# A change to a kernel

A Trainium2 kernel in Tile. Each change is traced through the code before it is run; then its result is given, and at the end why.

## The inputs

From the reference program:

~~~python
D_MODEL = 1024
BATCH = 1
SEQ = 512
DEPTH = 1
CHUNK = 64
Q_BLOCK = 128
EPS = 1e-6
ROPE_THETA = 10000.0
MLA_HEADS = 8
MLA_Q_RANK = 384
MLA_KV_RANK = 256
MLA_NOPE = 64
MLA_ROPE = 32
MLA_V = 64
GLA_HEADS = 4
GLA_DK = 64
GLA_DV = 128
GLA_GATE_RANK = 16
GLA_TAU = 16.0
N_BRANCH = 2
PEER_HEADS = 8
PEER_NKEYS = 128
PEER_HALF = 128
PEER_TOPK = 16
PEER_BLOCK = 128
PEER_EXPERTS = PEER_NKEYS * PEER_NKEYS
IN_SIZES = (MLA_Q_RANK, MLA_KV_RANK, MLA_ROPE, GLA_HEADS * GLA_DK, GLA_HEADS * GLA_DK, GLA_HEADS * GLA_DV, GLA_GATE_RANK, GLA_HEADS * GLA_DV, N_BRANCH * D_MODEL)
IN_WIDTH = sum(IN_SIZES)
kernel_name = 'hybrid_mla_gla_peer_block'
_drawn_inputs = setup_inputs
def setup_inputs(seed: int = 0) -> dict:
    key = jax.random.key(seed)
    ks = jax.random.split(key, 24)
    L, D = DEPTH, D_MODEL
    f32 = jnp.float32
    def nrm(k, shape, fan_in):
        return jax.random.normal(k, shape, f32) * (fan_in ** -0.5)
    def gain(k, shape):
        return 1.0 + 0.01 * jax.random.normal(k, shape, f32)
    x = jax.random.normal(ks[0], (BATCH, SEQ, D), f32)
    offset = jax.random.randint(ks[1], (BATCH, 1), 0, 4096, dtype=jnp.int32)
    positions = offset + jnp.arange(SEQ, dtype=jnp.int32)[None, :]
    return {
        'x': x,
        'positions': positions,
        'g_mix': gain(ks[2], (L, D)),
        'w_in': nrm(ks[3], (L, D, IN_WIDTH), D),
        'g_q_lat': gain(ks[4], (L, MLA_Q_RANK)),
        'w_qb': nrm(ks[5], (L, MLA_Q_RANK, MLA_HEADS * (MLA_NOPE + MLA_ROPE)), MLA_Q_RANK),
        'g_kv_lat': gain(ks[6], (L, MLA_KV_RANK)),
        'w_kvb': nrm(ks[7], (L, MLA_KV_RANK, MLA_HEADS * (MLA_NOPE + MLA_V)), MLA_KV_RANK),
        'w_a2': nrm(ks[8], (L, GLA_GATE_RANK, GLA_HEADS * GLA_DK), GLA_GATE_RANK),
        'b_a2': 0.1 * jax.random.normal(ks[9], (L, GLA_HEADS * GLA_DK), f32),
        'g_gla': gain(ks[10], (L, GLA_HEADS, GLA_DV)),
        'w_branch_a': nrm(ks[11], (L, MLA_HEADS * MLA_V, D), MLA_HEADS * MLA_V),
        'w_branch_b': nrm(ks[12], (L, GLA_HEADS * GLA_DV, D), GLA_HEADS * GLA_DV),
        'w_out': nrm(ks[13], (L, D, D), D),
        'g_ffn': gain(ks[14], (L, D)),
        'w_peer_q': nrm(ks[15], (L, D, PEER_HEADS * 2 * PEER_HALF), D),
        'peer_sub_keys': nrm(ks[16], (L, PEER_HEADS, 2, PEER_NKEYS, PEER_HALF), PEER_HALF),
        'peer_u': nrm(ks[17], (L, PEER_EXPERTS, D), D),
        'peer_v': nrm(ks[18], (L, PEER_EXPERTS, D), PEER_HEADS * PEER_TOPK),
        'g_final': gain(ks[19], (D,)),
    }
def setup_inputs(seed=0):
    import zlib
    import numpy as np
    out = dict(_drawn_inputs(seed))
    spreads = {}
    factors = {'g_mix': 7.426,
     'g_q_lat': 35.08,
     'g_kv_lat': 38.502,
     'b_a2': 3.729,
     'g_gla': 44.556,
     'g_ffn': 64.0,
     'g_final': 32.226}
    for name, (base, spread) in spreads.items():
        noise = np.random.default_rng([zlib.crc32(name.encode()), seed]).standard_normal(out[name].shape)
        drawn = base * np.exp(spread * noise) if base else spread * noise
        out[name] = jnp.asarray(drawn.astype(out[name].dtype))
    for name, factor in factors.items():
        out[name] = (out[name] * factor).astype(out[name].dtype)
    return out
~~~

## The kernel

This version passes the check below. Parts that the changes do not touch are left out, as marked.

~~~python
import math
from contextlib import ExitStack
import numpy as np
import concourse.bass as bass
import concourse.tile as tile
from concourse import mybir
from concourse._compat import with_exitstack
F32 = mybir.dt.float32
F32R = mybir.dt.float32r
BF = mybir.dt.bfloat16
F16 = mybir.dt.float16
I32 = mybir.dt.int32
U32 = mybir.dt.uint32
AF = mybir.ActivationFunctionType
OP = mybir.AluOpType
AX = mybir.AxisListType
PSUM = bass.MemoryType.PSUM
DRAM = bass.MemoryType.DRAM
D = 1024
T = 512
NC_D = D // 128
CHUNK = 64
EPS = 1e-6
QR, KVR, NOPE, ROPE, HV = 384, 256, 64, 32, 64
MH = 8
GH, GDK, GDV, GRANK, TAU = 4, 64, 128, 16, 16.0
PH, NK, TOPK = 8, 128, 16
NEG = -3.0e38
NA = 5
NF = 5
XAT = 120
VH, VL = 4, 3
CB = 4
VB = 4
PSH = ()
P15 = 8
AMID = (13, 15)
G1, GO = 0.125, 0.5
LEAD = 3000.0
GX, LAG = 3, 1
K1, K2 = (1, 3), (2, 7)
XB = 3
WB = 3
NGATE = 10
EARLY = list(range(16 - NGATE, 16))
FILL = (8, 1, 3)
FS, FV = (0, 0, 0, 0), (0, 2, 0, 2)
GT = 128
ND = T - GT
GC = 0.125
GBUF = 4
LEAVE = 8
BEFORE = 3
INV_FREQ = [float.fromhex(s) for s in (
# ... lines 55 to 58 left out
PAIRS = [TOPK // (a + 1) for a in range(TOPK)]
OFFS = [sum(PAIRS[:a]) for a in range(TOPK)]
NCAND = sum(PAIRS)
C_ID, C_IOTA = 0, 128
C_IND, C_INVF, C_SGN, C_STEP = 256, 258, 259, 260
C_GMIX, C_GQ, C_GKV, C_GGLA, C_GFFN = 276, 284, 287, 289, 293
NCONST = 301
def _consts():
    c = np.zeros((128, C_GMIX), np.float32)
    c[:, C_ID:C_ID + 128] = np.eye(128, dtype=np.float32)
    j = np.arange(128)
    c[:, C_IOTA:C_IOTA + 128] = j[None, :]
    c[:, C_IND] = j < CHUNK
    c[:, C_IND + 1] = j >= CHUNK
    c[:, C_INVF] = np.array(INV_FREQ, np.float32)[j % 16]
    c[:, C_SGN] = np.where(j % 32 < 16, -1.0, 1.0)
    c[:, C_STEP:C_STEP + TOPK] = [0] + PAIRS[:-1]
    return c
def _chunk_mask():
    j = np.arange(128)
    return ((j[:, None] > j[None, :]) & (j[:, None] // CHUNK == j[None, :] // CHUNK)).astype(np.float32)
def layout(x, positions, g_mix, w_in, g_q_lat, w_qb, g_kv_lat, w_kvb, w_a2, b_a2, g_gla, w_branch_a,
           w_branch_b, w_out, g_ffn, w_peer_q, peer_sub_keys, peer_u, peer_v, g_final):
    a = {}
    ct = np.ascontiguousarray
    def col(v):
        return ct(v.reshape(-1, 128).T)
# ... lines 86 to 104 left out
    kv = w_kvb[0].reshape(2, 128, MH, 128)
    a["wk"] = ct(kv[..., :64].reshape(2, 128, 4, 128).transpose(1, 2, 0, 3))
    a["wv"] = ct(kv[..., 64:].reshape(2, 128, 512).transpose(1, 0, 2))
    a["wa2"] = np.concatenate([w_a2[0], b_a2], axis=0)
    wa = w_branch_a[0].reshape(4, 128, 8, 128).transpose(2, 1, 0, 3)
    wb = w_branch_b[0].reshape(4, 128, 8, 128).transpose(2, 1, 0, 3)
    a["wab"] = ct(np.concatenate([wa, wb], axis=2))
    a["wo"] = ct(w_out[0].reshape(NC_D, 128, 8, 128).transpose(2, 1, 0, 3))
    a["wpq"] = ct(w_peer_q[0].reshape(NC_D, 128, 16, 128).transpose(2, 1, 0, 3))
    a["keys"] = ct(peer_sub_keys[0].reshape(16, 128, 128).transpose(2, 0, 1))
    a["u"] = ct(peer_u[0].reshape(128, 128, NC_D, 128).transpose(0, 3, 2, 1))
    a["uv"] = np.concatenate([peer_u[0], peer_v[0]], axis=1)
    a["v"] = ct(peer_v[0].reshape(128, 128, D))
    return a
def _free(x):
    n = 1
    for d in list(x.shape)[1:]:
        n *= d
    return n
class Metered:
    def __init__(self, engine, cost):
        self._engine, self._cost, self.ns = engine, cost, 0.0
    def __getattr__(self, name):
        f = getattr(self._engine, name)
        if not callable(f):
            return f
        def call(*args, **kw):
            self.ns += self._cost(name, args, kw)
            return f(*args, **kw)
        return call
def _dve_ns(name, args, kw):
    aps = [x for x in list(args) + list(kw.values()) if hasattr(x, "shape")]
    if not aps or name == "dma_start":
        return 0.0
    n = max(_free(x) for x in aps)
    short = all(x.dtype == F16 for x in aps if _free(x) == n)
    if name in ("tensor_tensor", "tensor_add") and short:
        n /= 2
    if name in ("tensor_scalar", "tensor_copy"):
        n /= 4 if short else 2
    return 110.0 + 1.13 * n
def _pe_ns(name, args, kw):
    if name == "transpose":
        return 112.0
    if name != "matmul":
        return 0.0
    out, w = args[0], args[1]
    n = _free(out)
    if w.dtype == F32:
        return 2 * max(112.0, n / 1.2 + 4)
    if w.dtype == F16:
        return n / 2.4 + 4.0
    return max(107.0, n / 2.4) + 13.0
@with_exitstack
def body(ctx, tc, a, out):
    nc = tc.nc
    pe, act, dve, pool, sp = (Metered(nc.tensor, _pe_ns), nc.scalar, Metered(nc.vector, _dve_ns), nc.gpsimd, nc.sync)
    ctx.enter_context(tc.manual_schedule())
    sb = ctx.enter_context(tc.tile_pool(name="sb", bufs=1))
    dr = ctx.enter_context(tc.tile_pool(name="dr", bufs=1, space=DRAM))
    ps = ctx.enter_context(tc.tile_pool(name="ps", bufs=1, space=PSUM))
    NT = T // 128
    cst = sb.tile([128, NCONST], F32, name="cst")
    ones = sb.tile([128, 128], F32, name="ones")
    ident = cst[:, C_ID:C_ID + 128]
    def cc(i, n=1):
        return cst[:, i:i + n]
    queue, raws, ready = [], {}, {}
    pos_of = {}
    state = {"loaded": 0, "split": 0}
    def want(key, src, n, view):
        pos_of[key] = len(queue)
        queue.append((key, src, n, view))
    def load_one():
        i = state["loaded"]
        if i < len(queue):
            raw = sb.tile([128, 1024], F32, name="raw", bufs=3)
            sp.dma_start(raw[:, :queue[i][2]], queue[i][1])
            raws[i] = raw
            state["loaded"] += 1
    half = []
    lo_home = [pool]
    def split_hi():
        i = state["split"]
        key, _, n, view = queue[i]
        raw = raws.pop(i)
        hi = sb.tile([128, 1024], F32R, name="whi", bufs=WB)
        lo = sb.tile([128, 1024], F32R, name="wlo", bufs=WB)
        act.activation(hi[:, :n], raw[:, :n], AF.Copy)
        half.append((key, n, view, raw, hi, lo))
        state["split"] += 1
    def split_lo(lo_eng=None):
        key, n, view, raw, hi, lo = half.pop(0)
        (lo_eng or lo_home[0]).tensor_tensor(lo[:, :n], raw[:, :n], hi[:, :n], op=OP.subtract)
        ready[key] = (view(hi[:, :n]), view(lo[:, :n]))
        load_one()
    def split_one(lo_eng=None):
        split_hi()
        split_lo(lo_eng)
    later = []
    def run(n=1000):
        for _ in range(n):
            if later:
                later.pop(0)()
    def weights(key):
        while half:
            split_lo()
        while state["split"] < min(pos_of[key] + 2, len(queue)):
            split_one()
        run(1)
        return ready.pop(key)
    def v8(x):
        return x.rearrange("p (c m) -> p c m", m=128)
    def w1(mt):
        want(("w1", mt), a["w1"][mt].rearrange("p c m -> p (c m)"), 1024, v8)
# ... lines 220 to 245 left out
    for e in range(len(AMID), 128):
        want(("u", e), a["u"][e].rearrange("p c m -> p (c m)"), 1024, v8)
    def mm3(out, w, x, first, last):
        pe.matmul(out, w[0], x[0], start=first, stop=False)
        pe.matmul(out, w[0], x[1], start=False, stop=False)
        pe.matmul(out, w[1], x[0], start=False, stop=last)
    def acc(out, ws, xs):
        n = len(ws)
        for i, (w, x) in enumerate(zip(ws, xs)):
            mm3(out, w, x, i == 0, i == n - 1)
    def pairs(hl, n):
        return [(hl[0][:, c], hl[1][:, c]) for c in range(n)]
    def pmm(name="pmm"):
        return ps.tile([128, T], F32, name=name, bufs=4 if name == "pmm" else 2)
    fx = ExitStack()
    fr = fx.enter_context(tc.tile_pool(name="fr", bufs=1))
    tp = [fr, 6]
    def tmp(dt=F32, n=T):
        return tp[0].tile([128, n], dt, name="tmp", bufs=tp[1])
    def split(hi, lo, src, lo_eng=None):
        act.activation(hi, src, AF.Copy)
        (lo_eng or dve).tensor_tensor(lo, src, hi, op=OP.subtract)
    def split_gain(dst, c, src, gain):
        act.activation(dst[0][:, c], src, AF.Copy, scale=gain)
        dve.scalar_tensor_tensor(dst[1][:, c], src, gain, dst[0][:, c], op0=OP.mult, op1=OP.subtract)
    def rstd(sq, n, r, defer=False):
        p = pmm("pst")
        pe.matmul(p, ones, sq, start=True, stop=True)
        ms = tmp()
        dve.tensor_scalar(ms, p, 1.0 / n, EPS, op0=OP.mult, op1=OP.add)
        def first():
            act.activation(r, ms, AF.Ln)
            act.activation(r, r, AF.Exp, scale=-0.5)
        def second():
            u = tmp()
            dve.scalar_tensor_tensor(u, r, -0.5, r, op0=OP.mult, op1=OP.mult)
            dve.tensor_tensor(u, u, ms, op=OP.mult)
            dve.scalar_tensor_tensor(r, u, 1.5, r, op0=OP.add, op1=OP.mult)
# ... lines 284 to 288 left out
    def squares(tiles):
        s = None
        for x in tiles:
            q = tmp()
            act.activation(q, x, AF.Square)
            if s is None:
                s = q
            else:
                dve.tensor_tensor(s, s, q, op=OP.add)
        return s
    xT = fr.tile([128, NC_D, T], F32, name="x16")
# ... lines 300 to 307 left out
    wa2 = fr.tile([GRANK + 1, GH * GDK], F32, name="wa2")
    pool.dma_start(wa2, a["wa2"])
    tri = fr.tile([128, 128], F32, name="tri")
    pool.dma_start(tri, a["tri"])
    pool.memset(ones, 1.0)
    h = [sb.tile([128, NC_D, T], F32R, name="act_hi"), sb.tile([128, NC_D, T], F32R, name="act_lo")]
    hx = pairs(h, NC_D)
    ssx = fr.tile([128, T], F32, name="rB", bufs=2)
# ... lines 316 to 318 left out
    def input_square(c):
        q = tmp() if c else ssx
        act.activation(q, xT[:, c], AF.Square)
        if c:
            dve.tensor_tensor(ssx, ssx, q, op=OP.add)
    later += [lambda c=c: [input_square(2 * c), input_square(2 * c + 1)] for c in range(4)]
    def further(key):
        if not half and state["split"] <= min(pos_of[key] + 2, len(queue) - 1):
            split_hi()
    def proj(key, xs=None, bank="pmm"):
        w = weights(key)
        p = pmm(bank)
        acc(p if key[0] != "u" else p[:, GT:], pairs(w, NC_D), xs or hx)
        if key[0] != "u":
            further(key)
        return p
    qlt = [fr.tile([128, 3, T], F32, name="t1"), fr.tile([128, 2, T], F32, name="t2")]
    ql = [qlt[0][:, i] for i in range(3)] + [qlt[1][:, i] for i in range(2)]
    rX = sb.tile([128, T], F32, name="r2")
    cosT = fr.tile([128, T], F32, name="cosT")
    sinT = fr.tile([128, T], F32, name="sinT")
    def rope_tables():
        pool.dma_start(posi, bass.AP(tensor=a["pos"].tensor, offset=a["pos"].offset, ap=[[0, 128], [1, T]]))
        two_pi = 2.0 * math.pi
        c1 = round(two_pi * 2 ** 9) / 2 ** 9
# ... lines 344 to 348 left out
        dve.tensor_scalar(ang, ang, cc(C_INVF), None, op0=OP.mult)
# ... lines 350 to 358 left out
        dve.tensor_scalar(sinT, ang, cc(C_SGN), None, op0=OP.mult)
        dve.scalar_tensor_tensor(ang, ang, -1.0, ang, op0=OP.mult, op1=OP.max)
        dve.tensor_scalar(cosT, ang, -1.0, math.pi / 2, op0=OP.mult, op1=OP.add)
        def sines():
            act.activation(sinT, sinT, AF.Sin)
            act.activation(cosT, cosT, AF.Sin)
# ... lines 365 to 379 left out
    for tt in range(NT):
        pe.matmul(rc[:, tt:tt + 1], rX[0:1, tt * 128:(tt + 1) * 128], ones[0:1, 0:1], start=True, stop=True)
    rcol = fr.tile([128, NT], F32, name="rcol")
    dve.tensor_copy(rcol, rc[:, :NT])
    lrT = fr.tile([128, T], F32, name="lrT")
# ... lines 385 to 394 left out
    la = sb.tile([128, NT, 256], F32, name="la")
    z = sb.tile([128, NT, 256], F32, name="kd")
    pv = [pmm() for _ in range(NT)]
    pk = [pmm("pk") for _ in range(2)]
    gv = fr.tile([128, NT, 512], F32, name="t6")
    kT = fr.tile([128, MH, T], F32, name="big2")
    for c in range(NC_D):
# ... lines 402 to 404 left out
        for tt in range(NT):
# ... lines 406 to 412 left out
        if c == 2:
            rq = fr.tile([128, T], F32, name="rB", bufs=2)
            rkv = fr.tile([128, T], F32, name="rB", bufs=2)
            qn = [fr.tile([128, 3, T], F32R, name="t3"), fr.tile([128, 3, T], F32R, name="t4")]
            knt = fr.tile([128, 4, T], F32R, name="t5")
            kn = [knt[:, 0:2], knt[:, 2:4]]
            def latent_norm(i):
                d, k, r, gcol = (qn, i, rq, C_GQ + i) if i < 3 else (kn, i - 3, rkv, C_GKV + i - 3)
                t = tmp()
                dve.scalar_tensor_tensor(t, ql[i], cc(gcol), r, op0=OP.mult, op1=OP.mult)
                split(d[0][:, k], d[1][:, k], t, dve)
# ... lines 424 to 433 left out
    for tt in range(NT):
# ... lines 435 to 437 left out
    act.activation(z, z, AF.Exp, scale=-1.0)
    act.activation(z, z, AF.Ln, bias=1.0)
    dve.scalar_tensor_tensor(la, z, -1.0 / TAU, la, op0=OP.mult, op1=OP.add)
    sgq = fr.tile([128, 6, T], F32, name="x16")
    sg, gq = sgq[:, 0:4], sgq[:, 4:6]
    kd = sb.tile([128, NT, 256], F32, name="kd")
    dec = fr.tile([128, 16], F32, name="dec")
# ... lines 445 to 447 left out
    for tt in range(NT):
# ... lines 449 to 456 left out
        for tt in range(NT):
# ... lines 458 to 465 left out
    st = fr.tile([128, 8, 2, 128], F32, name="t2")
    def gla_state(c):
        tt, r = c // 2, (c % 2) * 64
# ... lines 469 to 480 left out
    yb32 = fr.tile([128, 4, T], F32, name="t1")
    gsqs = []
    def gla_out(hd):
        if not gsqs:
            gsqs.append(fr.tile([128, 4, T], F32, name="t3"))
        gsq = gsqs[0]
        hp, s = divmod(hd, 2)
        p = pmm("pk")
        for c in range(8):
            pe.matmul(p[:, c * 64:c * 64 + 64], st[s * 64:s * 64 + 64, c, hp], gq[s * 64:s * 64 + 64, hp, c * 64:c * 64 + 64],
                      start=True, stop=True)
        act.activation(gsq[:, hd], p, AF.Square)
        dve.scalar_tensor_tensor(yb32[:, hd], p, cc(C_GGLA + hd), sg[:, hd], op0=OP.mult, op1=OP.mult)
    rg = {}
    def gla_norm(heads):
        gsq = gsqs[0]
        for hd in heads:
            rg[hd] = fr.tile([128, T], F32, name="rB", bufs=2)
        for hd in heads:
            p = pmm("pst")
            pe.matmul(p, ones, gsq[:, hd], start=True, stop=True)
            dve.tensor_scalar(gsq[:, hd], p, 1.0 / GDV, EPS, op0=OP.mult, op1=OP.add)
        for hd in heads:
            act.activation(rg[hd], gsq[:, hd], AF.Ln)
        for hd in heads:
            act.activation(rg[hd], rg[hd], AF.Exp, scale=-0.5)
    def gla_scale(hd):
        r = rg[hd]
        u = tmp()
        dve.scalar_tensor_tensor(u, r, -0.5, r, op0=OP.mult, op1=OP.mult)
        pool.tensor_tensor(u, u, gsqs[0][:, hd], op=OP.mult)
        later.append(lambda: gla_scaled(hd, u))
    def gla_scaled(hd, u):
        r = rg[hd]
        dve.scalar_tensor_tensor(r, u, 1.5, r, op0=OP.add, op1=OP.mult)
        pool.tensor_tensor(yb32[:, hd], yb32[:, hd], r, op=OP.mult)
    between = [lambda c=c: gla_state(c) for c in range(8)] + [lambda hd=hd: gla_out(hd) for hd in range(4)]
    qT = fr.tile([128, MH, T], F32, name="big1")
# ... lines 519 to 557 left out
    vt = fr.tile([128, NT, 512], F32, name="t7")
    for tt in range(NT):
        ts = slice(tt * 128, (tt + 1) * 128)
# ... lines 561 to 566 left out
    scale = (NOPE + ROPE) ** -0.5
    ya32 = fr.tile([128, 4, T], F32, name="t2")
    both = fr.tile([128, 2 * NT, T], F32, name="x16")
    probs = {}
    po = [None]
    def scores(hd):
        pr = both[:, (hd % 2) * NT:(hd % 2 + 1) * NT]
        st4 = fr.tile([128, 16], F32, name="stat", bufs=3)
# ... lines 575 to 585 left out
    gated = dr.tile([16, 128, T], F32, name="gated")
# ... lines 587 to 603 left out
    def piece(n):
        for _ in range(n):
            next(gates, None)
    def fill(n):
        while half:
            split_lo()
        while gpend:
            i, p = gpend.pop(0)
            t = tmp()
            dve.tensor_tensor(t, p, rX, op=OP.mult)
            sp.dma_start(gated[i], t)
        piece(n)
    scores(0)
    def normalise(hd):
        pr, st4 = probs[hd]
        dve.reciprocal(st4[:, 12:16], st4[:, 8:12])
        for i in range(NT):
            n = (i + 1) * 128
            dve.tensor_scalar(pr[:, i, :n], pr[:, i, :n], st4[:, 12 + i:13 + i], None, op0=OP.mult)
    def values(hd):
        pr, _ = probs.pop(hd)
# ... lines 625 to 627 left out
        pt = fr.tile([128, NT, T], F32, name="t5" if hd % 2 else "t6")
# ... lines 629 to 644 left out
    for hd in range(MH):
# ... lines 646 to 648 left out
        if hd in (0, 2):
# ... lines 650 to 654 left out
        if hd in (1, 3):
            gla_scale(hd - 1)
        fill(FILL[2])
        if hd == 4:
            run()
            yb = [fr.tile([128, 4, T], F32R, name="t3"), fr.tile([128, 4, T], F32R, name="t4")]
# ... lines 661 to 669 left out
    for _ in gates:
        fill(0)
    fill(0)
    ya = [fr.tile([128, 4, T], F32R, name="t5"), fr.tile([128, 4, T], F32R, name="t6")]
    for c in range(4):
        split(ya[0][:, c], ya[1][:, c], ya32[:, c], dve)
    mg = [fr.tile([128, NC_D, T], F32R, name="big1"), fr.tile([128, NC_D, T], F32R, name="big2")]
    x2 = fr.tile([128, NC_D, T], F32, name="x16")
    sp.dma_start(x2, a["xT"])
    gin = {}
    def gate_load(i):
        if i in EARLY:
            gin[i] = tmp()
            sp.dma_start(gin[i], gated[i])
# ... lines 684 to 707 left out
    h2 = [[fr.tile([128, 4, T], F32R, name=n) for n in ("t3", "t4")], [fr.tile([128, 4, T], F32R, name=n) for n in ("t5", "t6")]]
    h2x = [(h2[0][c // 4][:, c % 4], h2[1][c // 4][:, c % 4]) for c in range(NC_D)]
    ss = fr.tile([128, T], F32, name="rB", bufs=2)
    mgx = pairs(mg, NC_D)
    for mt in range(8):
        p = proj(("wo", mt), mgx)
        dve.tensor_tensor(x2[:, mt], x2[:, mt], p, op=OP.add)
        act.activation(h2x[mt][0], x2[:, mt], AF.Copy, scale=cc(C_GFFN + mt))
        dve.scalar_tensor_tensor(h2x[mt][1], x2[:, mt], cc(C_GFFN + mt), h2x[mt][0], op0=OP.mult, op1=OP.subtract)
        if mt == 0:
            act.activation(ss, x2[:, mt], AF.Square)
        else:
            q = tmp()
            act.activation(q, x2[:, mt], AF.Square)
            dve.tensor_tensor(ss, ss, q, op=OP.add)
    r2 = sb.tile([128, T], F32, name="r2")
    hn = [sb.tile([128, NC_D, T], F32R, name="act_hi"), sb.tile([128, NC_D, T], F32R, name="act_lo")]
    h2d = [(hn[0][:, c, GT:], hn[1][:, c, GT:]) for c in range(NC_D)]
    def normed(c):
        q = tmp()
        dve.scalar_tensor_tensor(q[:, GT:], x2[:, c, GT:], cc(C_GFFN + c), r2[:, GT:], op0=OP.mult, op1=OP.mult)
        split(h2d[c][0], h2d[c][1], q[:, GT:], pool)
    x2d = dr.tile([128, NC_D, ND], F32, name="x2d")
    sp.dma_start(x2d, x2[:, :, GT:])
    srt = sb.tile([128, NT, 16, TOPK], F32, name="la")
    idx = sb.tile([128, NT, 16, TOPK], U32, name="kd")
    keys = fr.tile([128, 16, 128], F32, name="t7")
    sp.dma_start(keys, a["keys"])
    qq = {}
    def product_keys(mt):
        sc = pmm("pk")
        q = qq.pop(mt)
        for tt in range(NT):
            ts = slice(tt * 128, (tt + 1) * 128)
            pe.matmul(sc[:, ts], q[:, ts], keys[:, mt], start=True, stop=True)
        for tt in range(NT):
# ... lines 744 to 751 left out
    hd = dr.tile([2, 128, D], F32, name="hd")
    ht = [fr.tile([128, D], F32, name=n) for n in ("t2", "big2")]
    dg = fr.tile([128, NC_D, 128], F32, name="t1")
    for c in range(NC_D):
        pool.tensor_tensor(dg[:, c], ident, cc(C_GFFN + c).to_broadcast([128, 128]), op=OP.mult)
    r2c = sb.tile([128, NT], F32, name="r2c")
    def columns_of():
        rc = pmm("pst")
        for tt in range(NT):
            pe.matmul(rc[:, tt:tt + 1], r2[0:1, tt * 128:(tt + 1) * 128], ones[0:1, 0:1], start=True, stop=True)
        act.activation(r2c, rc[:, :NT], AF.Copy)
    def rows_of(i):
        ph = pmm("pst")
        for c in range(4):
            pe.matmul(ph[:, c * 128:(c + 1) * 128], x2[:, 4 * i + c, :GT], dg[:, 4 * i + c], start=True, stop=True)
        act.activation(ht[0][:, i * 512:(i + 1) * 512], ph, AF.Copy, scale=r2c[:, 0:1])
        if i:
            sp.dma_start(hd[0], ht[0])
    def plain_rows_of(i):
        ph = pmm("pst")
        for c in range(4):
            pe.transpose(ph[:, c * 128:(c + 1) * 128], x2[:, 4 * i + c, :GT], ident)
        act.activation(ht[1][:, i * 512:(i + 1) * 512], ph, AF.Copy)
        if i:
            sp.dma_start(hd[1], ht[1])
    aside = [columns_of] + [lambda i=i: rows_of(i) for i in range(2)] + [lambda i=i: plain_rows_of(i) for i in range(2)]
    ups = iter(range(128))
    pend = []
    def up():
        e = next(ups, None)
        if e is not None:
            pend.append((e, proj(("u", e), h2d, "pk")))
    def pieces():
        while True:
            e = next(ups, None)
            if e is None:
                return
            while half:
                split_lo()
            while ("u", e) not in ready:
                split_one()
            w = ready.pop(("u", e))
            p = pmm()
            for c, (x, y) in enumerate(zip(pairs(w, NC_D), h2d)):
                mm3(p[:, GT:], x, y, c == 0, c == NC_D - 1)
                if c == NC_D - 1:
                    pend.append((e, p))
                yield e, c
    todo = pieces()
    left = [128]
    def some(n):
        for _ in range(n):
            if left[0]:
                e, c = next(todo)
                if c == 2 and state["split"] <= pos_of["u", e] + 2:
                    split_hi()
                if c == NC_D - 1:
                    left[0] -= 1
    place = []
    NB = [128]
    gad = dr.tile([NB[0], 128, ND], F32, name="gad")
    def up_out(keep=0):
        while len(pend) > keep:
            e, p = pend.pop(0)
            if not place:
                g = tmp(n=ND)
            elif e < NB[0]:
                g = place[0].tile([128, ND], F32, name="gx", bufs=GX)
            else:
                g = ga[e] = dn.tile([128, ND], F32, name="gf", bufs=NF)
            act.activation(g, p[:, GT:], AF.Gelu)
            if e < NB[0]:
                act.dma_start(gad[e], g)
    for mt in range(16):
        if mt in AMID:
            some(NC_D)
            up_out()
        p = proj(("wpq", mt), h2x)
        if 3 <= mt < 3 + NC_D:
            normed(mt - 3)
        if mt > 2 and aside:
            aside.pop(0)()
        if mt == 0:
            rstd(ss, D, r2, defer=True)
# ... lines 836 to 843 left out
    for _ in range(2):
# ... lines 845 to 850 left out
    for tt in range(NT):
        dve.tensor_scalar(srt[:, tt], srt[:, tt], r2c[:, tt:tt + 1], None, op0=OP.mult)
    fx.close()
    pa = ax.enter_context(tc.tile_pool(name="pa", bufs=1))
    place.append(pa)
    gp = pa
    hrep, gout = (gp.tile([128, D], F32, name=n) for n in ("hrep", "gout"))
    sp.dma_start(hrep, hd[0])
    sp.dma_start(gout, hd[1])
    gidx = gp.tile([128, 128], I32, name="gidx")
    ggat = gp.tile([128, 128], F32, name="ggat")
    gact = gp.tile([128, 128], F32, name="gact")
    gsteps = [129]
    def gather():
        rows = {}
        def fetch(n):
            if n < 128:
                rows[n] = gp.tile([128, 2 * D], F32, name="rows", bufs=GBUF)
                pool.indirect_dma_start(out=rows[n], out_offset=None, in_=a["uv"],
                                        in_offset=bass.IndirectOffsetOnAxis(ap=gidx[:, n:n + 1], axis=0))
        for n in range(GBUF - 2):
            fetch(n)
        yield
        for n in range(129):
            gsteps[0] -= 1
            if n < 128:
                fetch(n + GBUF - 2)
                r, g = rows[n][:, :D], gact[:, n:n + 1]
                dve.scalar_tensor_tensor(r, r, 1.0, hrep, op0=OP.mult, op1=OP.mult, accum_out=g)
                act.activation(g, g, AF.Gelu)
                act.activation(g, g, AF.Copy, scale=ggat[:, n:n + 1])
            if n:
                dve.scalar_tensor_tensor(gout, rows.pop(n - 1)[:, D:], gact[:, n - 1:n], gout, op0=OP.mult, op1=OP.add)
            yield
    gathering = gather()
    owed = [0.0]
    def gathered(n):
        owed[0] += n
        while owed[0] >= 1.0:
            owed[0] -= 1.0
            next(gathering, None)
    rx = ExitStack()
    pr = rx.enter_context(tc.tile_pool(name="pr", bufs=1))
    NS = PH * TOPK
    i1T, i2T, gh, gl = [pr.tile([128, ND], F16, name=n) for n in ("i1T", "i2T", "gh", "gl")]
    TB = 32
    EG = 4
    gd = dr.tile([128 // EG, 128, T // TB, EG * TB], F32, name="gd")
    GS = 2.0 ** 15
    def route(tt):
        s4 = srt[:, tt].rearrange("p (h s) k -> p h s k", s=2)
        fi = pr.tile([128, 16, TOPK], F16, name="fi")
        dve.tensor_copy(fi, idx[:, tt])
        fi = fi.rearrange("p (h s) k -> p h s k", s=2)
        kx = pr.tile([128, 3, TOPK, PH, TOPK], F16, name="kx")
        d1 = pr.tile([128, PH, TOPK], F16, name="d1")
        dve.tensor_copy(d1[:, :, 0:1], fi[:, :, 0, 0:1])
        dve.tensor_tensor(d1[:, :, 1:], fi[:, :, 0, 1:], fi[:, :, 0, :15], op=OP.subtract)
        spread_k = [128, TOPK, PH, TOPK]
        cand = pr.tile([128, PH, NCAND], F32, name="cand")
# ... lines 911 to 916 left out
        best = pr.tile([128, PH, TOPK], F32, name="best")
        pos = pr.tile([128, PH, TOPK], U32, name="pos")
        ge = pr.tile([128, TOPK, NS], F16, name="ge")
# ... lines 920 to 939 left out
        g = pr.tile([128, PH, TOPK], F32, name="gate")
        sm = pr.tile([128, 2, PH], F32, name="gsum")
        dve.tensor_tensor(g, best, best[:, :, 0:1].to_broadcast([128, PH, TOPK]), op=OP.subtract)
        act.activation(g, g, AF.Exp)
        pf = pr.tile([128, NS], F16, name="pf")
# ... lines 945 to 947 left out
        e1 = pr.tile([128, NS], F32, name="e1")
        e2 = pr.tile([128, NS], F32, name="e2")
        cb = pr.tile([128, NS], F16, name="cb")
# ... lines 951 to 972 left out
        while n > 1:
            dve.tensor_tensor(m2[:, :n], m2[:, :n], m2[:, n:2 * n], op=OP.add)
            n //= 2
        yield
        dve.tensor_tensor(e2, m2[:, 0], m2[:, 1], op=OP.add)
        for _ in range(6):
            yield
        if tt == 0:
            dve.scalar_tensor_tensor(e1, e1, float(NK), e2, op0=OP.mult, op1=OP.add)
            dve.tensor_copy(gidx, e1)
            dve.tensor_copy(ggat, g.rearrange("p h k -> p (h k)"))
            return
        ts = slice(tt * 128 - GT, (tt + 1) * 128 - GT)
        p = pmm()
        for i, x in enumerate((e1, e2, g.rearrange("p h k -> p (h k)"))):
            pe.transpose(p[:, i * 128:(i + 1) * 128], x, ident)
        act.activation(i1T[:, ts], p[:, :128], AF.Copy)
        act.activation(i2T[:, ts], p[:, 128:256], AF.Copy)
        act.activation(gh[:, ts], p[:, 256:384], AF.Copy, scale=GS)
        dve.scalar_tensor_tensor(gl[:, ts], p[:, 256:384], GS, gh[:, ts], op0=OP.mult, op1=OP.subtract)
    SPT = TB // 8
    gst, hot = {}, {}
    def onehot(o):
        full = [128, 4, 128, 2]
        it = iota[:, None].to_broadcast(full)
        t0 = 8 * o - GT
        def col(x):
            return x[:, t0:t0 + 8].rearrange("p (g t) -> p g t", t=2)[:, :, None, :].to_broadcast(full)
        e1, e2, eh, el = [pr.tile([128, 4, 128, 2], F16, name=n, bufs=b) for n, b in (("x1", XB), ("x2", 1), ("xh", XB), ("xl", XB))]
        dve.tensor_tensor(e2, it, col(i2T), op=OP.is_equal)
        (pool if o % 4 in PSH else dve).tensor_tensor(el, e2, col(gl), op=OP.mult)
        dve.tensor_tensor(eh, e2, col(gh), op=OP.mult)
        dve.tensor_tensor(e1, it, col(i1T), op=OP.is_equal)
        hot[o] = e1, eh, el
    def spread(o):
        tb, k = divmod(o, SPT)
        if k == 0:
            gst[tb] = pr.tile([128, 128, TB], F32, name="gs", bufs=2)
        gs = gst[tb]
        e1, eh, el = hot.pop(o)
        for q in range(2):
            p = ps.tile([128, 4, 128], F32, name="pst" if q else "pk", bufs=2)
            for i in range(4):
                g, t = 2 * q + i // 2, i % 2
                pe.matmul(p[:, i], eh[:, g, :, t], e1[:, g, :, t], start=True, stop=False)
                pe.matmul(p[:, i], el[:, g, :, t], e1[:, g, :, t], start=False, stop=True)
            act.activation(gs[:, :, 8 * k + 4 * q:8 * k + 4 * q + 4], p.rearrange("p t i -> p i t"), AF.Copy,
                           scale=1.0 / GS)
        if k == SPT - 1:
            parts = 4 if tb == T // TB - 1 else 1
            n = 128 // parts
            for i in range(parts):
                act.dma_start(gd[i * n // EG:(i + 1) * n // EG, :, tb].rearrange("g p x -> p g x"),
                              gs[:, i * n:(i + 1) * n].rearrange("p (g j) t -> p g (j t)", j=EG))
    up_out()
    split_hi()
    iota = pr.tile([128, 128, 2], F16, name="iota")
    act.activation(iota, cc(C_IOTA, 128)[:, :, None].to_broadcast([128, 128, 2]), AF.Copy)
    step = pr.tile([128, TOPK, NS], F16, name="step")
    act.activation(step, cc(C_STEP, TOPK)[:, :, None].to_broadcast([128, TOPK, NS]), AF.Copy)
    begun = pe.ns - LEAD, dve.ns
    def fill():
        while left[0] and pe.ns - begun[0] < dve.ns - begun[1]:
            some(1)
            while half:
                split_lo()
            up_out(LAG)
    for tt in range(GT // 128 + 1):
        for _ in route(tt):
            if tt:
                gathered(G1)
            fill()
    rt, due = None, 0.0
    O0, NO = GT // 8, T // 8
    for o in range(O0, NO + 1):
        if o < NO:
            if o == O0 or o % 16 == 0:
                for _ in rt or ():
                    fill()
                rt = route(o // 16 + 1) if o // 16 + 1 < NT else None
                rate = 24.0 / (min(16, 16 - o % 16) - 1)
            onehot(o)
            fill()
            due += rate
            while due >= 1.0:
                due -= 1.0
                if rt and next(rt, 1):
                    rt = None
                fill()
        if o > O0:
            spread(o - 1)
        gathered(GO)
        fill()
    rx.close()
    dn = ax.enter_context(tc.tile_pool(name="dn", bufs=1))
    NG = 128 // EG
    NTB = ND // TB
    NBK = ND // 128
    ga = {}
    vst, vraw, gts, cs = {}, {}, {}, {}
    rest = -(128 - left[0] + LEAVE) % EG
    NB[0] = 128 - left[0] + LEAVE + rest
# ... lines 1075 to 1087 left out
    def v_load(queue=sp):
        n = vpos[0]
        if n < 128:
            vraw[n] = dn.tile([128, D], F32, name="vraw", bufs=VB)
            queue.dma_start(vraw[n], a["v"][order[n]])
            vpos[0] += 1
    def v_hi(n):
        if n < 128:
            hi = dn.tile([128, D], F32R, name="vhi", bufs=VH)
            act.activation(hi, vraw[n], AF.Copy)
            vst[n] = hi, None
    def v_lo(n):
        if n < 128:
            lo = dn.tile([128, D], F32R, name="vlo", bufs=VL)
            dve.tensor_tensor(lo, vraw.pop(n), vst[n][0], op=OP.subtract)
            vst[n] = vst[n][0], lo
            v_load()
    def g_load(n, queue=sp):
        if n < NG:
            gts[n] = dn.tile([128, NTB, EG, TB], F32, name="gt", bufs=2)
            queue.dma_start(gts[n], gd[seq[n], :, GT // TB:].rearrange("p b (j t) -> p b j t", j=EG))
    def weigh(n):
        if n < 128:
            e = order[n]
            x3 = ga[e].rearrange("p (b t) -> p b t", t=TB)
            dve.tensor_tensor(x3, x3, gts[n // EG][:, :, n % EG], op=OP.mult)
            if n % EG == EG - 1:
                g_load(n // EG + 2)
    def c_hi(n):
        if n < 128:
            hi = dn.tile([128, ND], F32R, name="chi", bufs=CB)
            act.activation(hi, ga[order[n]], AF.Copy)
            cs[n] = hi, None
    def c_lo(n):
        if n < 128:
            lo = dn.tile([128, ND], F32R, name="clo", bufs=VL)
            dve.tensor_tensor(lo, ga.pop(order[n]), cs[n][0], op=OP.subtract)
            cs[n] = cs[n][0], lo
            used.add(order[n])
    def refill(queue=sp):
        while made[0] < len(kept) and (made[0] < NA or kept[made[0] - NA] in used):
            e = kept[made[0]]
            ga[e] = dn.tile([128, ND], F32, name="ga", bufs=NA)
            queue.dma_start(ga[e], gad[e])
            made[0] += 1
    def ups_due(n):
        wanted = sum(e >= NB[0] for e in order[:n])
        k = 0
        while made[1] + k < len(fresh) and (made[1] + k < NF or fresh[made[1] + k - NF] in used) and (
                k < 1 or made[1] + k < wanted):
            k += 1
        return k
    def trail(n):
        while left[0] > n:
            some(NC_D)
            while half:
                split_lo()
            gathered(GC)
            up_out()
    sums = {}
    def products(n, b, d):
        hi, lo = (x[:, b * 128:(b + 1) * 128] for x in cs[n])
        vh, vl = (x[:, d * 512:(d + 1) * 512] for x in vst[n])
        if n == 0:
            sums[b, d] = pmm("pmm" if b < 2 else "pst")
        p = sums[b, d]
        pe.matmul(p, hi, vh, start=n == 0, stop=False, skip_group_check=True)
        pe.matmul(p, lo, vh, start=False, stop=False, skip_group_check=True)
        pe.matmul(p, hi, vl, start=False, stop=n == 127, skip_group_check=True)
    def down(n):
        for b in range(NBK):
            for d in range(2):
                products(n, b, d)
    trail(LEAVE + rest - 1)
    for _ in range(VB):
# ... lines 1163 to 1178 left out
    for _ in range(2):
# ... lines 1180 to 1183 left out
    fin = dn.tile([128, 4, 8], F32, name="fin")
    def finish(row, halves):
        f = fin[:, row]
        o = gp.tile([128, 2 * D], F32, name="rows", bufs=GBUF)[:, :D]
# ... lines 1188 to 1201 left out
    ENDS = 2
    AHEAD = 8
    for n in range(128 - ENDS):
# ... lines 1205 to 1216 left out
        if n == XAT:
            x2v = [sb.tile([128, 1024], F32, name="raw", bufs=3).rearrange("p (c t) -> p c t", t=128) for _ in range(NBK)]
            for b in range(NBK):
                sp.dma_start(x2v[b], x2d[:, :, b * 128:(b + 1) * 128])
        if n == XAT + 3:
            gfin = dn.tile([128, D], F32, name="vraw", bufs=VB)
# ... lines 1223 to 1230 left out
    for _ in gathering:
# ... lines 1232 to 1242 left out
_INS = ['x', 'positions', 'g_mix', 'w_in', 'g_q_lat', 'w_qb', 'g_kv_lat', 'w_kvb', 'w_a2', 'b_a2', 'g_gla', 'w_branch_a',
        'w_branch_b', 'w_out', 'g_ffn', 'w_peer_q', 'peer_sub_keys', 'peer_u', 'peer_v', 'g_final']
def kernel(**inputs):
# ... lines 1246 to 1249 left out
    aps = {n: nc.dram_tensor(f"in_{n}", v.shape, mybir.dt.from_np(v.dtype), kind="ExternalInput").ap()
           for n, v in arrays.items()}
    out = nc.dram_tensor("out_t", (T, D), F32, kind="ExternalOutput").ap()
# ... lines 1253 to 1258 left out
~~~

## The check

Each version is built for the chip and then run in the instruction-level simulator with its race detector on. The run must end, and the outputs must be finite and agree with the reference within bounds. A version can fail by a data race, a semaphore race, a deadlock, NaN or inf, wrong values, a read of memory that it has not written, or a refusal by the build. The simulator fills memory that was never written with NaN and refuses most reads of bytes that still belong to an earlier tile. Tile gives a tile its slot at its first write; tiles of one tag take their slots in the order in which the code first writes them, while other ready work may be reordered; a deadlock over slots is found when the kernel is built. The race detector takes semaphore waits and drains, with what follows from them, as order. Queue order serves between TensorE's matmuls and transposes, except in the row-tile case below; on another engine it does not order a compute instruction's write after an earlier compute instruction's read, whatever the distance. It also counts as data races, when nothing orders them, two engines on one PSUM bank and 32-partition quadrant, reads included; two matmuls from different row tiles of one tiling mode into one bank and quadrant; and two Pool instructions in which different Q7 cores both read or both write the same 16 partitions, the cores being counted from each operand's start partition. A wait on an engine's compute instruction covers its earlier compute instructions. Most reads of SBUF or PSUM bytes last written under another tensor's name are refused, padding included.

## Change 1, to the kernel above

~~~diff
--- before.py
+++ after.py
@@ -35,7 +35,7 @@
 PSH = ()
 P15 = 8
 AMID = (13, 15)
-G1, GO = 0.125, 0.5
+GO = 0.9
 LEAD = 3000.0
 GX, LAG = 3, 1
 K1, K2 = (1, 3), (2, 7)
@@ -47,6 +47,8 @@
 FS, FV = (0, 0, 0, 0), (0, 2, 0, 2)
 GT = 128
 ND = T - GT
+GU = 32
+GD = GT + GU
 GC = 0.125
 GBUF = 4
 LEAVE = 8
@@ -113,6 +115,7 @@
     a["wpq"] = ct(w_peer_q[0].reshape(NC_D, 128, 16, 128).transpose(2, 1, 0, 3))
     a["keys"] = ct(peer_sub_keys[0].reshape(16, 128, 128).transpose(2, 0, 1))
     a["u"] = ct(peer_u[0].reshape(128, 128, NC_D, 128).transpose(0, 3, 2, 1))
+    a["ur"] = ct(peer_u[0])
     a["uv"] = np.concatenate([peer_u[0], peer_v[0]], axis=1)
     a["v"] = ct(peer_v[0].reshape(128, 128, D))
     return a
@@ -328,7 +331,7 @@
     def proj(key, xs=None, bank="pmm"):
         w = weights(key)
         p = pmm(bank)
-        acc(p if key[0] != "u" else p[:, GT:], pairs(w, NC_D), xs or hx)
+        acc(p if key[0] != "u" else p[:, GD:], pairs(w, NC_D), xs or hx)
         if key[0] != "u":
             further(key)
         return p
@@ -722,11 +725,11 @@
             dve.tensor_tensor(ss, ss, q, op=OP.add)
     r2 = sb.tile([128, T], F32, name="r2")
     hn = [sb.tile([128, NC_D, T], F32R, name="act_hi"), sb.tile([128, NC_D, T], F32R, name="act_lo")]
-    h2d = [(hn[0][:, c, GT:], hn[1][:, c, GT:]) for c in range(NC_D)]
+    h2d = [(hn[0][:, c, GD:], hn[1][:, c, GD:]) for c in range(NC_D)]
     def normed(c):
         q = tmp()
-        dve.scalar_tensor_tensor(q[:, GT:], x2[:, c, GT:], cc(C_GFFN + c), r2[:, GT:], op0=OP.mult, op1=OP.mult)
-        split(h2d[c][0], h2d[c][1], q[:, GT:], pool)
+        dve.scalar_tensor_tensor(q[:, GD:], x2[:, c, GD:], cc(C_GFFN + c), r2[:, GD:], op0=OP.mult, op1=OP.mult)
+        split(h2d[c][0], h2d[c][1], q[:, GD:], pool)
     x2d = dr.tile([128, NC_D, ND], F32, name="x2d")
     sp.dma_start(x2d, x2[:, :, GT:])
     srt = sb.tile([128, NT, 16, TOPK], F32, name="la")
@@ -774,7 +777,19 @@
         act.activation(ht[1][:, i * 512:(i + 1) * 512], ph, AF.Copy)
         if i:
             sp.dma_start(hd[1], ht[1])
-    aside = [columns_of] + [lambda i=i: rows_of(i) for i in range(2)] + [lambda i=i: plain_rows_of(i) for i in range(2)]
+    hu = dr.tile([GU, D], F32, name="hu")
+    hut = []
+    def u_rows_of(i):
+        if not i:
+            hut.append(fr.tile([128, D], F32, name="t2"))
+        ph = pmm("pst")
+        for c in range(4):
+            pe.matmul(ph[0:GU, c * 128:(c + 1) * 128], x2[:, 4 * i + c, GT:GD], dg[:, 4 * i + c], start=True, stop=True)
+        act.activation(hut[0][0:GU, i * 512:(i + 1) * 512], ph[0:GU], AF.Copy, scale=r2c[0:GU, 1:2])
+        if i:
+            sp.dma_start(hu, hut[0][0:GU])
+    aside = [columns_of] + [lambda i=i: rows_of(i) for i in range(2)] + [lambda i=i: plain_rows_of(i) for i in range(2)] \
+        + [lambda i=i: u_rows_of(i) for i in range(2)]
     ups = iter(range(128))
     pend = []
     def up():
@@ -793,7 +808,7 @@
             w = ready.pop(("u", e))
             p = pmm()
             for c, (x, y) in enumerate(zip(pairs(w, NC_D), h2d)):
-                mm3(p[:, GT:], x, y, c == 0, c == NC_D - 1)
+                mm3(p[:, GD:], x, y, c == 0, c == NC_D - 1)
                 if c == NC_D - 1:
                     pend.append((e, p))
                 yield e, c
@@ -809,7 +824,7 @@
                     left[0] -= 1
     place = []
     NB = [128]
-    gad = dr.tile([NB[0], 128, ND], F32, name="gad")
+    gad = dr.tile([NB[0], 128, ND - GU], F32, name="gad")
     def up_out(keep=0):
         while len(pend) > keep:
             e, p = pend.pop(0)
@@ -819,9 +834,9 @@
                 g = place[0].tile([128, ND], F32, name="gx", bufs=GX)
             else:
                 g = ga[e] = dn.tile([128, ND], F32, name="gf", bufs=NF)
-            act.activation(g, p[:, GT:], AF.Gelu)
+            act.activation(g[:, GU:], p[:, GD:], AF.Gelu)
             if e < NB[0]:
-                act.dma_start(gad[e], g)
+                act.dma_start(gad[e], g[:, GU:])
     for mt in range(16):
         if mt in AMID:
             some(NC_D)
@@ -856,12 +871,57 @@
     gp = pa
     hrep, gout = (gp.tile([128, D], F32, name=n) for n in ("hrep", "gout"))
     sp.dma_start(hrep, hd[0])
-    sp.dma_start(gout, hd[1])
+    for i in range(4):
+        sp.dma_start(gout[i * GU:(i + 1) * GU], hu)
     gidx = gp.tile([128, 128], I32, name="gidx")
     ggat = gp.tile([128, 128], F32, name="ggat")
     gact = gp.tile([128, 128], F32, name="gact")
-    gsteps = [129]
+    tall = gp.tile([128, GU], F32, name="tall")
+    gsteps = [GU // 2 + 129]
+    def gather_u():
+        rows = {}
+        def fetch(n):
+            if n < GU // 2:
+                rows[n] = gp.tile([128, 2 * D], F32, name="rows", bufs=GBUF)
+                for i in range(2):
+                    pool.indirect_dma_start(out=rows[n][:, i * D:(i + 1) * D], out_offset=None, in_=a["ur"],
+                                            in_offset=bass.IndirectOffsetOnAxis(ap=ulist[0][:, 2 * n + i:2 * n + i + 1], axis=0))
+        for n in range(GBUF - 1):
+            fetch(n)
+        yield
+        for n in range(GU // 2):
+            gsteps[0] -= 1
+            r = rows.pop(n)
+            for i in range(2):
+                x = r[:, i * D:(i + 1) * D]
+                dve.scalar_tensor_tensor(x, x, 1.0, gout, op0=OP.mult, op1=OP.mult, accum_out=ulist[1][:, 2 * n + i:2 * n + i + 1])
+            fetch(n + GBUF - 1)
+            yield
+        _, ua, gu, au = ulist
+        act.activation(ua, ua, AF.Gelu)
+        for i in range(4):
+            pool.dma_start(au[0:GU, i * GU:(i + 1) * GU], ua[i * GU:(i + 1) * GU])
+        pool.dma_start(gout, hd[1])
+        yield
+        yield
+        gu, au, s, rs = gu[0:GU], au[0:GU], ua[0:GU, 0:1], ua[0:GU, 1:2]
+        dve.tensor_tensor(gu, gu, au, op=OP.mult)
+        act.activation(au, gu, AF.Abs)
+        yield
+        dve.reduce_max(s, au, axis=AX.X)
+        dve.tensor_scalar(s, s, 1e-30, None, op0=OP.max)
+        dve.reciprocal(rs, s)
+        dve.tensor_scalar(gu, gu, rs, None, op0=OP.mult)
+        dve.tensor_scalar(au[:, 0:GU], ident[0:GU, 0:GU], s, None, op0=OP.mult)
+        yield
+        p = pmm()
+        pe.transpose(p[:, 0:GU], gu, ident[0:GU, 0:GU])
+        pe.matmul(p[:, GU:2 * GU], ones[0:GU], au[:, 0:GU], start=True, stop=True)
+        act.activation(tall, p[:, GU:2 * GU], AF.Copy)
+        act.activation(gh[:, 0:GU], p[:, 0:GU], AF.Copy, scale=GS)
+        dve.scalar_tensor_tensor(gl[:, 0:GU], p[:, 0:GU], GS, gh[:, 0:GU], op0=OP.mult, op1=OP.subtract)
     def gather():
+        yield from gather_u()
         rows = {}
         def fetch(n):
             if n < 128:
@@ -897,6 +957,8 @@
     EG = 4
     gd = dr.tile([128 // EG, 128, T // TB, EG * TB], F32, name="gd")
     GS = 2.0 ** 15
+    ulist = [pr.tile([128, 128 // 4], I32, name="uidx"), pr.tile([128, 128 // 4], F32, name="uact"),
+             pr.tile([128, 128], F32, name="ugat"), gact]
     def route(tt):
         s4 = srt[:, tt].rearrange("p (h s) k -> p h s k", s=2)
         fi = pr.tile([128, 16, TOPK], F16, name="fi")
@@ -982,14 +1044,25 @@
             dve.tensor_copy(gidx, e1)
             dve.tensor_copy(ggat, g.rearrange("p h k -> p (h k)"))
             return
+        u = 0
+        if tt == 1:
+            u = GU
+            x, xi = (y.rearrange("p h k -> p (h k)")[0:GU] for y in (best, pos))
+            xi = xi.bitcast(I32)
+            dve.scalar_tensor_tensor(x, e1[0:GU], float(NK), e2[0:GU], op0=OP.mult, op1=OP.add)
+            dve.tensor_copy(xi, x)
+            dve.tensor_copy(ulist[2][0:GU], g.rearrange("p h k -> p (h k)")[0:GU])
+            for i in range(4):
+                pool.dma_start(ulist[0][i * GU:(i + 1) * GU], xi[:, i * GU:(i + 1) * GU])
         ts = slice(tt * 128 - GT, (tt + 1) * 128 - GT)
+        tg = slice(tt * 128 - GT + u, (tt + 1) * 128 - GT)
         p = pmm()
         for i, x in enumerate((e1, e2, g.rearrange("p h k -> p (h k)"))):
             pe.transpose(p[:, i * 128:(i + 1) * 128], x, ident)
         act.activation(i1T[:, ts], p[:, :128], AF.Copy)
         act.activation(i2T[:, ts], p[:, 128:256], AF.Copy)
-        act.activation(gh[:, ts], p[:, 256:384], AF.Copy, scale=GS)
-        dve.scalar_tensor_tensor(gl[:, ts], p[:, 256:384], GS, gh[:, ts], op0=OP.mult, op1=OP.subtract)
+        act.activation(gh[:, tg], p[:, 256 + u:384], AF.Copy, scale=GS)
+        dve.scalar_tensor_tensor(gl[:, tg], p[:, 256 + u:384], GS, gh[:, tg], op0=OP.mult, op1=OP.subtract)
     SPT = TB // 8
     gst, hot = {}, {}
     def onehot(o):
@@ -1019,7 +1092,7 @@
             act.activation(gs[:, :, 8 * k + 4 * q:8 * k + 4 * q + 4], p.rearrange("p t i -> p i t"), AF.Copy,
                            scale=1.0 / GS)
         if k == SPT - 1:
-            parts = 4 if tb == T // TB - 1 else 1
+            parts = 4 if tb == GT // TB else 1
             n = 128 // parts
             for i in range(parts):
                 act.dma_start(gd[i * n // EG:(i + 1) * n // EG, :, tb].rearrange("g p x -> p g x"),
@@ -1039,18 +1112,18 @@
             up_out(LAG)
     for tt in range(GT // 128 + 1):
         for _ in route(tt):
-            if tt:
-                gathered(G1)
             fill()
     rt, due = None, 0.0
-    O0, NO = GT // 8, T // 8
-    for o in range(O0, NO + 1):
-        if o < NO:
-            if o == O0 or o % 16 == 0:
+    turn = list(range(GD // 8, T // 8)) + list(range(GT // 8, GD // 8))
+    for i, o in enumerate(turn + [None]):
+        if o is not None:
+            if o >= GD // 8 and (i == 0 or o % 16 == 0):
                 for _ in rt or ():
                     fill()
                 rt = route(o // 16 + 1) if o // 16 + 1 < NT else None
                 rate = 24.0 / (min(16, 16 - o % 16) - 1)
+            if o == GT // 8:
+                assert gsteps[0] < 128
             onehot(o)
             fill()
             due += rate
@@ -1059,8 +1132,8 @@
                 if rt and next(rt, 1):
                     rt = None
                 fill()
-        if o > O0:
-            spread(o - 1)
+        if i:
+            spread(turn[i - 1])
         gathered(GO)
         fill()
     rx.close()
@@ -1110,6 +1183,7 @@
         if n < 128:
             e = order[n]
             x3 = ga[e].rearrange("p (b t) -> p b t", t=TB)
+            act.activation(ga[e][:, :GU], tall, AF.Copy)
             dve.tensor_tensor(x3, x3, gts[n // EG][:, :, n % EG], op=OP.mult)
             if n % EG == EG - 1:
                 g_load(n // EG + 2)
@@ -1128,7 +1202,7 @@
         while made[0] < len(kept) and (made[0] < NA or kept[made[0] - NA] in used):
             e = kept[made[0]]
             ga[e] = dn.tile([128, ND], F32, name="ga", bufs=NA)
-            queue.dma_start(ga[e], gad[e])
+            queue.dma_start(ga[e][:, GU:], gad[e])
             made[0] += 1
     def ups_due(n):
         wanted = sum(e >= NB[0] for e in order[:n])
~~~

### Trace

1. The diff in order.
 - Constants: G1 goes, GO = 0.9, GU = 32, GD = 160.
 - `layout`: "ur", peer_u as [16384, 1024].
 - `proj`, h2d, `normed`, `pieces`: columns from GD instead of GT, 352 wide.
 - `hu` (DRAM [32, 1024]) and `u_rows_of`, using tag t2, a pst bank, dg and r2c; two more entries in `aside`.
 - gad 352 wide; `up_out` writes `g[:, GU:]`.
 - gout filled from four copies of hu; `tall` [128, 32]; gsteps 145.
 - `gather_u`: tag rows, ulist, gact, gh, gl, one pmm bank.
 - `route(1)`: index list, gates, and a narrowed gh/gl write.
 - `spread`: the split store moves to tb 4. The loop order is now 20..63, then 16..19.
 - `weigh`: act copies tall into `ga[e][:, :GU]`. `refill` loads `ga[e][:, GU:]`.

2. Narrowed ups. `normed` writes h2d columns 160..511, and `mm3(p[:, GD:], ...)` uses exactly those. Each output has 352 fp32 values in one bank. The Gelu reads `p[:, GD:]` into `g[:, GU:]`: 352 into 352. `act.dma_start(gad[e], g[:, GU:])` stores 352, and refill loads the same. No printed line reads columns 0..31 of a gx tile. This closes.

3. `u_rows_of`. Is t2 still held by ht[0]? `aside` runs columns_of, rows_of 0 and 1, plain_rows_of 0 and 1, then u_rows_of 0 and 1, on mt 3 to 9 of 16. All seven run. ht[0]'s last reader is the store to hd[0], issued at mt 5. hut's first write at mt 8 comes later in code, so its slot wait points backward. 4 KiB fits a tag that already held `[128, 8, 2, 128]` fp32.
 The matmul has lhsT x2 [128, 32] and rhs dg [128, 128], giving ph[0:32, 128]. Each group starts and stops on its own columns. act reads ph[0:GU], which is fully written, and `r2c[0:GU, 1:2]` is tokens 128..159. hu is therefore the normalised row set. Correct.

4. List building in `route(1)`. `best` and `pos` are reused as x and xi. The scalar_tensor_tensor writes best from e1*128 + e2 and leaves e1 and e2 intact for the transposes. The exp of g read best earlier. xi is a bitcast view of the same pos tile, so the name is unchanged. Maximum index is 127*128 + 127 = 16383, in bounds.
 The four DMAs put slot 32i + j of token t at uidx[32i + t, j]; all 128 partitions by 32 columns are written. ugat is written in rows 0..31 only; is more read? `gu[0:GU]` limits it. Closed. Route(2) rewrites pos under the same tag, behind the DMA that reads it, so Tile orders that.

5. `gather_u` slots. rows has four. Fetch 0, 1, 2 first. Trip n=0 uses row 0, then fetches 3 into slot 3. n=1 uses row 1, then fetches 4 into row 0's slot, whose readers are already issued. n=15 fetches nothing. `gather` then fetches 0 and 1 over consumed tiles. No first write needs a later reader, so no slot cycle forms. Both 1024-column halves are written before being read.
 Partition 32i + t multiplies its gathered row by gout, which holds hu[t] four times over. The accumulator fills all 32 columns of uact, so the Gelu over ua sees only written data.

6. Return path. `au[0:GU, 32i:32i+32]` receives ua[32i:32i+32], so au[t, 32i+j] is slot 32i+j, matching gu. The four DMAs cover au[0:32, 0:128]. s and rs reuse ua columns 0 and 1 after those DMAs read ua, a write-after-read that Tile tracks. gout is reloaded from hd[1] after the last product reads it.
 s is at least 1e-30, so rs is finite. If a row were all zero, gu would stay zero.

7. PSUM use. `pe.transpose(p[:, 0:GU], gu, ident[0:GU, 0:GU])` turns [32, 128] into [128, 32]. The ones matmul has K = 32 and writes columns 32..63. Do the two come from different row tiles? Both operands start at partition 0, so both use row tile 0 and queue order serves. The second start clears bits, not data, as the Trainium skill's PSUM page states, and the first result is not accumulated onto. Act and DVE reads of the bank are serialised by Tile's bank tracking.
 Values in [-1, 1] times 32768 fit fp16. tall[p, t] = s[t]. All operands are legal.

8. Is gh[:, 0:32] written before onehot(16)? turn has 44 entries, 20..63, then 16..19. At i = 44 there have been 44 calls of 0.9, about 39 steps. Step 1 fetches and steps 2 to 17 do the 16 trips. Steps 18 to 21 end at its last yields, and step 22 writes tall, gh and gl and enters `gather`. Steps 23 to 39 decrement 17 more, so gsteps = 145 - 16 - 17 = 112, and the assert below 128 holds. ulist and gh are also finished with before `rx.close()`.

9. Loop order. At i=0, o=20, route(2) starts with rate 24/11. At o=32 the rest of it is drained before onehot(32), and route(3) begins. At o=48, route(3) is drained and rt becomes None. 16..19 skip that block. Spread gets 20..63, then 16..19: tb 5..15, then 4, each starting at k=0 and storing at k=3. The trip with None spreads 19. Every gd block from tb 4 on is stored; tb 4, the last, is split in four.

10. `weigh`. Does the first block match tall? x3 block 0 is ga columns 0..31, tokens 128..159, and gts starts at GT//TB = 4, the same tokens. The result is s * (a/s) = a, scattered by i1 and i2. Repeated experts across heads add, as they should. act writes columns 0..31 before the DVE product; c_hi then reads all 384. The other writer covers 32..383. tall lies in pa, still open.

11. Pacing. Each up now costs less PE time and DVE does more gathering, so `left[0]` at rx.close falls. NB and rest follow from it, but the lines building order, kept and fresh are left out, so a very small left cannot be tested. Space grows by 128 bytes in pa and 768 in pr per partition before padding; the total cannot be formed.

12. Weighing. No fault follows from printed lines. The riskiest new access is onehot(16) to onehot(19) reading gh[:, 0:32], closed by the turn order with its assert (112 < 128). What remains is the unseen pacing of the last ups and space. The forecast is a pass.

Verdict before the run: it passes the check (chance of passing: 77 in 100).

### Result

The version passed the check. It also gave the right result on a Trainium2 chip.

## Why change 1 passed

A near version produced NaN or inf:

~~~text
NonfiniteError: gh_4232 has 168 nonfinite elements, 4.1015625%
~~~

From that version to this one (the hunks that bear on the fault; 2 others are left out):

~~~diff
--- before.py
+++ after.py
@@ -875,4 +877,5 @@
     ggat = gp.tile([128, 128], F32, name="ggat")
     gact = gp.tile([128, 128], F32, name="gact")
+    tall = gp.tile([128, GU], F32, name="tall")
     gsteps = [GU // 2 + 129]
     def gather_u():
@@ -902,8 +905,18 @@
         yield
         yield
-        dve.tensor_tensor(gu[0:GU], gu[0:GU], au[0:GU], op=OP.mult)
+        gu, au, s, rs = gu[0:GU], au[0:GU], ua[0:GU, 0:1], ua[0:GU, 1:2]
+        dve.tensor_tensor(gu, gu, au, op=OP.mult)
+        act.activation(au, gu, AF.Abs)
+        yield
+        dve.reduce_max(s, au, axis=AX.X)
+        dve.tensor_scalar(s, s, 1e-30, None, op0=OP.max)
+        dve.reciprocal(rs, s)
+        dve.tensor_scalar(gu, gu, rs, None, op0=OP.mult)
+        dve.tensor_scalar(au[:, 0:GU], ident[0:GU, 0:GU], s, None, op0=OP.mult)
         yield
         p = pmm()
-        pe.transpose(p[:, 0:GU], gu[0:GU], ident[0:GU, 0:GU])
+        pe.transpose(p[:, 0:GU], gu, ident[0:GU, 0:GU])
+        pe.matmul(p[:, GU:2 * GU], ones[0:GU], au[:, 0:GU], start=True, stop=True)
+        act.activation(tall, p[:, GU:2 * GU], AF.Copy)
         act.activation(gh[:, 0:GU], p[:, 0:GU], AF.Copy, scale=GS)
         dve.scalar_tensor_tensor(gl[:, 0:GU], p[:, 0:GU], GS, gh[:, 0:GU], op0=OP.mult, op1=OP.subtract)
@@ -1170,7 +1183,7 @@
         if n < 128:
             e = order[n]
-            x3 = ga[e][:, GU:].rearrange("p (b t) -> p b t", t=TB)
-            act.activation(ga[e][:, :GU], gts[n // EG][:, 0, n % EG], AF.Copy)
-            dve.tensor_tensor(x3, x3, gts[n // EG][:, GU // TB:, n % EG], op=OP.mult)
+            x3 = ga[e].rearrange("p (b t) -> p b t", t=TB)
+            act.activation(ga[e][:, :GU], tall, AF.Copy)
+            dve.tensor_tensor(x3, x3, gts[n // EG][:, :, n % EG], op=OP.mult)
             if n % EG == EG - 1:
                 g_load(n // EG + 2)
~~~

Tokens 128 to 159 now put gate times activation into `gh`, an F16 tile, through `scale=GS` with GS = 2.0 ** 15. The largest finite fp16 is 65504, so the product overflows once its magnitude reaches about 2. That limit belongs to the fp16 format, and the message shows its effect.

For the other tokens the tile holds softmax gates of at most 1, or 32768 after scaling, which fits. The activations are much larger: `g_ffn` carries a factor of 64 and `peer_u` rows have spread 1024 ** -0.5, so a typical pre-Gelu value is in the tens.

The near version transposed the raw `gu[0:GU]` product and scaled it. Its message counts 168 nonfinite elements, 4.1015625%, which is 168 of 4096, exactly the 128 by 32 block `gh[:, 0:GU]`.

Here `dve.reduce_max(s, au, axis=AX.X)` and `dve.tensor_scalar(gu, gu, rs, None, op0=OP.mult)` bring each token's row to magnitude about 1. The size s travels in fp32 through the ones matmul into `tall`, and `act.activation(ga[e][:, :GU], tall, AF.Copy)` restores it before the weighting product. The near version's `weigh` had no such factor.

The trace in hindsight. The forecast was right. Step 7 decided it: "Values in [-1, 1] times 32768 fit fp16", with step 6 showing the divisor finite and step 10 showing s multiplied back. Two steps are loosely worded: in step 4 it is the subtraction before the exp that reads `best`, and in step 8 `turn` has 48 entries, 44 of them ahead of 16. Recounted: 44 calls of 0.9 give 39 steps, the 22nd writes `gh`, and 145 - 16 - 17 = 112; 24/11, the index 16383 and 768 added bytes also hold. The last step named the order before onehot(16) as riskiest; the near run shows that the fp16 range was the sharper risk. Step 11 left pacing and space open because of left-out lines; the pass settles both for this version.

To carry over. When a change puts a new quantity into an existing fp16 tile with a fixed scale, recompute its largest magnitude from the inputs against 65504. If it is normalised first, check that the factor is restored exactly once.
